# A change to a kernel

A Trainium2 kernel in raw Bass. Each change is traced through the code before it is run; then its result is given, and at the end why.

## The inputs

From the reference program:

~~~python
D_MODEL = 1024
BATCH = 1
SEQ = 512
DEPTH = 1
DEC_BATCH = 8
DEC_SEQ = 4
PAST_LEN = 2048
PAGE_SIZE = 128
CONV_W = D_MODEL // 2
CONV_K = 3
HEAD_DIM = 64
N_HEADS = (D_MODEL // 2) // HEAD_DIM
N_KV = 2
GROUP = N_HEADS // N_KV
ATT_W = N_HEADS * HEAD_DIM
KV_W = N_KV * HEAD_DIM
WINDOW = 128
Q_BLOCK = WINDOW
ATT_SCALE = HEAD_DIM ** -0.5
N_BRANCH = 2
IN_W = 3 * CONV_W + ATT_W + 2 * KV_W + N_BRANCH * D_MODEL
N_EXPERTS = 32
TOP_K = 4
D_FF = D_MODEL
SWIGLU_ALPHA = 1.702
SWIGLU_LIMIT = 7.0
MOE_BLOCK = 128
PLE_DIM = 256
RMS_EPS = 1e-5
kernel_name = "hybrid_gated_conv_swa_moe_step"
_drawn_inputs = setup_inputs
def setup_inputs(seed: int = 0) -> dict:
    key = jax.random.key(seed)
    ks = jax.random.split(key, 32)
    f32 = jnp.float32
    wb = min(WINDOW, PAST_LEN)
    nrm = lambda k, shape, s: jax.random.normal(k, shape, f32) * s
    gain = lambda k, shape: 1.0 + 0.01 * jax.random.normal(k, shape, f32)
    return {
        "x_prompt": nrm(ks[0], (BATCH, SEQ, D_MODEL), 1.0),
        "x_sample": nrm(ks[1], (DEC_BATCH, DEC_SEQ, D_MODEL), 1.0),
        "state_conv": nrm(ks[2], (DEPTH, DEC_BATCH, CONV_K - 1, CONV_W), 0.5),
        "cache_k": nrm(ks[3], (DEPTH, DEC_BATCH, wb, N_KV, HEAD_DIM), 1.0),
        "cache_v": nrm(ks[4], (DEPTH, DEC_BATCH, wb, N_KV, HEAD_DIM), 1.0),
        "p_prompt": nrm(ks[5], (DEPTH, BATCH, SEQ, PLE_DIM), 1.0),
        "p_sample": nrm(ks[6], (DEPTH, DEC_BATCH, DEC_SEQ, PLE_DIM), 1.0),
        "g_mix": gain(ks[7], (DEPTH, D_MODEL)),
        "w_in": nrm(ks[8], (DEPTH, D_MODEL, IN_W), D_MODEL ** -0.5),
        "conv_w": nrm(ks[9], (DEPTH, CONV_K, CONV_W), CONV_K ** -0.5),
        "sinks": nrm(ks[10], (DEPTH, N_HEADS), 0.5),
        "w_branch": nrm(ks[11], (DEPTH, N_BRANCH, CONV_W, D_MODEL), CONV_W ** -0.5),
        "w_out": nrm(ks[12], (DEPTH, D_MODEL, D_MODEL), D_MODEL ** -0.5),
        "g_ffn": gain(ks[13], (DEPTH, D_MODEL)),
        "w_router": nrm(ks[14], (DEPTH, D_MODEL, N_EXPERTS), D_MODEL ** -0.5),
        "b_router": nrm(ks[15], (DEPTH, N_EXPERTS), 0.01),
        "w_up": nrm(ks[16], (DEPTH, N_EXPERTS, D_MODEL, 2 * D_FF), D_MODEL ** -0.5),
        "b_up": nrm(ks[17], (DEPTH, N_EXPERTS, 2 * D_FF), 0.01),
        "w_down": nrm(ks[18], (DEPTH, N_EXPERTS, D_FF, D_MODEL), D_FF ** -0.5),
        "b_down": nrm(ks[19], (DEPTH, N_EXPERTS, D_MODEL), 0.01),
        "g_ple": gain(ks[20], (DEPTH, D_MODEL)),
        "w_ple_gate": nrm(ks[21], (DEPTH, D_MODEL, D_MODEL), D_MODEL ** -0.5),
        "w_ple": nrm(ks[22], (DEPTH, PLE_DIM, D_MODEL), PLE_DIM ** -0.5),
        "g_final": gain(ks[23], (D_MODEL,)),
    }
def setup_inputs(seed=0):
    import zlib
    import numpy as np
    out = dict(_drawn_inputs(seed))
    spreads = {}
    factors = {'b_up': 8.0, 'b_down': 8.0, 'g_ple': 200.0, 'g_final': 196.224}
    for name, (base, spread) in spreads.items():
        noise = np.random.default_rng([zlib.crc32(name.encode()), seed]).standard_normal(out[name].shape)
        drawn = base * np.exp(spread * noise) if base else spread * noise
        out[name] = __import__('jax').numpy.asarray(drawn.astype(out[name].dtype))
    for name, factor in factors.items():
        out[name] = (out[name] * factor).astype(out[name].dtype)
    return out
~~~

## The kernel

This version passes the check below. Parts that the changes do not touch are left out, as marked.

~~~python
import math
from contextlib import ExitStack
import numpy as np
import concourse.bass as bass
from concourse import mybir
F32 = mybir.dt.float32
F32R = mybir.dt.float32r
I32 = mybir.dt.int32
U32 = mybir.dt.uint32
ALU = mybir.AluOpType
ACT = mybir.ActivationFunctionType
AX_X = mybir.AxisListType.X
P = 128
D = 1024
# ... lines 15 to 18 left out
T = SEQ + TS
NT = 5
# ... lines 21 to 33 left out
NEXP, TOPK = 32, 4
# ... lines 35 to 39 left out
SLOPE = [2.0 ** (-8.0 * (h + 1) / NH) for h in range(NH)]
CH = 2048
PP_ORDER = [0, 4, 1, 2, 3]
PP_BANK = [2, 1, 4, 1, 4]
BIAS_SLOT = [3, 0, 3, 3, 3]
GATE_SLOT = [1, 0, 1, 0, 1]
RAW_MIX = 4
SPL_MIX = 2
SETS = 3
CAP = 32 * SETS
LAPS = (T - 1) // CAP
LB = 256
Z_CHUNKS = 9
PAIRS = 4
BR_CHUNKS = 3 * PAIRS
WO_CHUNKS = 4
KH = KT // 2
WO_OF = [[0, 2], [1, 3]]
ORDER = [4, 0, 1, 2, 3]
AT = [ORDER.index(i) for i in range(NT)]
NM = Z_CHUNKS + BR_CHUNKS + WO_CHUNKS
UPC, DNC = 8, 4
BLK = UPC + DNC
PEEL = 6
SMALL = (2, 3)
SCAP, SBANKS = 64, 2
SPIN = 3
STASH = 7
MAXOVER = (T * TOPK - NEXP) // CAP
NB = NEXP + MAXOVER
ROWS_DUMP = T + P
KROWS = 1024
PLE_CHUNKS = 4
def tiles_after(c):
# ... lines 74 to 80 stand in the diff
def build(nc, A, O):
    with ExitStack() as ctx:
        def sem(name):
            return ctx.enter_context(nc.semaphore(name))
        SB0 = (nc.sbuf_base + 31) // 32 * 32
        nc.alloc_sbuf_tensor("slab", [P, 212800 // 4], F32)
        def at(name, shape, dt, off):
            n = int(np.prod(shape[1:])) * 4
            assert off + n <= 212800, (name, off + n)
            return nc.alloc_sbuf_tensor_at(name, shape, dt, offset=SB0 + off)
        CB = CH * 4
        raw2 = [at(f"raw_pair{q}", [P, 2 * CH], F32, 2 * q * CB) for q in range(BLK // 2)]
        raw = [raw2[s // 2][:, CH * (s % 2):CH * (s % 2) + CH] for s in range(BLK)]
        wh = [at(f"wh{s}", [P, CH], F32R, (4 + s if s < 2 else 10) * CB) for s in range(3)]
        wl = [at(f"wl{s}", [P, CH], F32R, (6 + s if s < 2 else 11) * CB) for s in range(3)]
        XA, XB = 8 * CB, 10 * CB
        R0 = 12 * CB
        R1 = R0 + 2 * KT * T * 4
        R2 = R1 + 2 * KT * T * 4
        RC = R2 + 39680
        aTh = at("aTh", [P, KT, T], F32R, R0)
        aTl = at("aTl", [P, KT, T], F32R, R0 + KT * T * 4)
        yTh = at("yTh", [P, 2 * CT, T], F32R, R1)
        yTl = at("yTl", [P, 2 * CT, T], F32R, R1 + KT * T * 4)
        xin = at("xin", [P, NT, D], F32, R1)
        brow = at("brow", [NEXP, 3 * D], F32, R1 + NT * D * 4)
        bhi = at("bhi", [NEXP, 3 * D], F32R, XA)
        blo = at("blo", [NEXP, 3 * D], F32R, XB)
        ckrow = at("ckrow", [P, NSEQ, P], F32, XA + 12288)
        ksT = at("ksT", [P, NSEQ, P], F32, XB)
        vc = at("vc", [P, NSEQ, P], F32, XB + 12288)
        Ss = at("Ss", [P, 2, 160], F32, XB + 4096)
        PsT = at("PsT", [P, 2, P], F32, XB + 5376)
# ... lines 114 to 164 left out
        before = at("before", [P, NT, NEXP], F32, off); off += (NT * NEXP * 4 + 31) // 32 * 32
# ... lines 166 to 210 left out
        bd3 = at("bd3", [3 * NEXP, D], F32R, R2 + 13824)
# ... lines 212 to 214 left out
        gT3 = at("gT3", [3 * NEXP, T], F32R, R0 + 30944)
# ... lines 216 to 228 left out
        yl = at("yl", [P, D], F32R, R0 + 12288)
# ... lines 230 to 271 left out
        sst = small("sst", [P, 2, 8])
# ... lines 273 to 292 left out
        ps = nc.alloc_psum_tensor("ps", [P, 8, 512], F32)
# ... lines 294 to 306 left out
        x_in = [sem(f"x_in{i}") for i in range(NT)]
# ... lines 308 to 401 left out
        y_done = sem("y_done")
        y_side = sem("y_side")
# ... lines 404 to 407 left out
        pair_sum = sem("pair_sum")
        y_add = sem("y_add")
# ... lines 410 to 430 left out
        sq_in = sem("sq_in")
# ... lines 432 to 452 left out
        def _(sp):
            for i in range(NT):
                src = A["x_prompt"][0, P * i:P * i + P] if i < 4 else A["x_sample"].rearrange("n t d -> (n t) d")
                sp.dma_start(xin[0:ROWS[i], i, :], src).then_inc(x_in[i], 16)
# ... lines 457 to 604 left out
            body(STASH + 1, False)
            sp.dma_start(gpc[:], A["g_ple_cols"]).then_inc(gf_in, 16)
            sp.dma_start(gate_r[0][:], A["w_ple_chunks"][1]).then_inc(ple_in, 16)
            with sp.Fori(STASH + 2, end) as i:
                body(i, False)
            e_prev = sp.value_load(tabE[0:1, bass.ds(nb - 1, 1)], min_val=0, max_val=NEXP - 1)
            for l in range(DNC):
                sp.wait_ge(tiles_done, TB + 12 * nb - 16 + l + 1)
                sp.dma_start(raw[l][:], one(w_dn, bass.ds(e_prev, 1), l)).then_inc(landed[l], 16)
            sp.wait_ge(xh_done, nb)
            for g in range(3):
                sp.dma_start(bd3[NEXP * g:NEXP * g + NEXP].bitcast(F32), bs_dram[:, g % 2, 2 * FF:]).then_inc(bd_in, 16)
            sp.wait_ge(tiles_done, TB + 12 * nb - 11)
            sp.dma_start(gate_r[1][:], A["w_ple_chunks"][2]).then_inc(landed[4], 16)
            sp.wait_ge(tiles_done, TB + 12 * nb - 10)
            sp.dma_start(gate_r[2][:], A["w_ple_chunks"][3]).then_inc(landed[5], 16)
            y_parts = y_dram.rearrange("(k t) d -> t k d", k=TOPK)
            def tile_rows(i):
                rows = slice(P * i, P * i + P)
                sp.dma_start(hq[i][:], h_dram[rows]).then_inc(x_in[i], 16)
                sp.dma_start(yk[i % 2][:, 0:2, :], y_parts[rows, 0:2, :]).then_inc(x_in[i], 16)
                sp.dma_start(yk[i % 2][:, 2:4, :], y_parts[rows, 2:4, :]).then_inc(x_in[i] if i else y_in, 16)
            sp.wait_ge(scattered, 16 * nb - 16)
            tile_rows(0)
            sp.wait_ge(tiles_done, TB + 12 * nb - 7)
            sp.dma_start(gate_r[3][:], A["w_ple_chunks"][4]).then_inc(landed[8], 16)
            sp.wait_ge(tiles_done, TB + 12 * nb)
            tile_rows(1)
            g_final = A["g_final"].rearrange("(a d) -> a d", a=1)
            sp.wait_ge(gsum_done, 1)
            sp.dma_start(gfin[:], A["g_final_rows"]).then_inc(gf4_in, 16)
            sp.wait_ge(y_add, 8)
            tile_rows(2)
# ... lines 638 to 644 stand in the diff
                cols = slice(QD * j, QD * j + QD)
                sp.dma_start(hq[4][TS * j:TS * j + TS], h_dram[SEQ:T, cols]).then_inc(x_in[4], 16)
                sp.dma_start(yk4[TS * j:TS * j + TS], y_parts[SEQ:T, :, cols]).then_inc(x_in[4], 16)
            for i in range(NT - 1):
                dst = O["y_prompt"][0, P * i:P * i + P]
                for hf in range(2):
                    cols = slice(512 * hf, 512 * hf + 512)
                    sp.wait_ge(o_done, 2 * i + hf + 1)
                    sp.dma_start(dst[:, cols], hq[i][:, cols]).then_inc(out_done, 16)
            sp.wait_ge(o_done, 9)
            dst = O["y_sample"].rearrange("n t d -> (n t) d")
            for j in (0, 1):
                sp.dma_start(dst[:, QD * j:QD * j + QD], hq[4][TS * j:TS * j + TS]).then_inc(out_done, 16)
            sp.wait_ge(out_done, 16 * 14)
            sp.wait_ge(kv_out, 16 * 18)
            sp.wait_ge(conv_out, 32)
        @block.gpsimd
        def _(pool):
            nc.gpsimd.memset(upP[:, :, 0:2], 0.0).then_inc(zero_done, 1)
            nc.gpsimd.memset(qbd[:], 0.0).then_inc(zero_done, 1)
            pool.wait_ge(br_in, 32)
            lin_bias = brow[:, 0:2 * FF].rearrange("e (n t) -> e n t", t=2)[:, :, 1]
            nc.gpsimd.tensor_scalar(lin_bias, lin_bias, 1.0, None, ALU.add).then_inc(b_one, 1)
            def rows_from(index, count=CAP):
                nc.gpsimd.indirect_dma_start(xg[0:count], None, m_dram, bass.IndirectOffsetOnAxis(ap=index, axis=0),
                                             bounds_check=T - 1, oob_is_err=False).then_inc(gathered, 16)
            def gather(b):
                nc.gpsimd.tensor_copy(iug[:], rowi[:, bass.ds(b, 1)]).then_inc(pool_set, 1)
                pool.drain()
                rows_from(iug[0:CAP, 0:1])
            def rows_to(index, count=CAP):
                nc.gpsimd.indirect_dma_start(y_dram, bass.IndirectOffsetOnAxis(ap=index, axis=0), yrow[0:count], None,
                                             bounds_check=TOPK * KROWS - 1, oob_is_err=False).then_inc(scattered, 16)
            def scatter(i):
                pool.wait_ge(y_done, i + 1)
                pool.wait_ge(y_side, i + 1)
                nc.gpsimd.tensor_copy(ius[:], dsti[:, bass.ds(i, 1)]).then_inc(pool_set, 1)
                pool.drain()
                rows_to(ius[0:CAP, 0:1])
            pool.wait_ge(rows_out[1], 32)
            pool.wait_ge(rows_out[0], 96)
            pool.wait_ge(row0_step, 2)
            rows_from(iug[0:CAP, 0:1])
            pool.wait_ge(row1_step, 2)
            pool.wait_ge(xh_done, 1)
            rows_from(ius[0:CAP, 0:1])
            pool.wait_ge(tab_done, 1)
            last = pool.value_load(tabN[0:1, 2:3], min_val=NEXP - 1, max_val=NEXP + MAXOVER - 1)
            nb = pool.value_load(tabN[0:1, 1:2], min_val=NEXP - PEEL, max_val=NEXP + MAXOVER - PEEL) + PEEL
            pool.wait_ge(row_step, 11)
            for b in range(2, PEEL + 1):
                pool.wait_ge(xh_done, b)
                count = SCAP if b in SMALL else CAP
                rows_from(rowi[0:count, b:b + 1], count)
                if b == 3:
                    pool.wait_ge(zeroed, 16 * TOPK)
                if b >= 3:
                    if b > 3:
                        pool.wait_ge(scattered, 16 * (b - 3))
                    pool.wait_ge(y_done, b - 2)
                    pool.wait_ge(y_side, b - 2)
                    count = SCAP if b - 3 in SMALL else CAP
                    rows_to(dsti[0:count, b - 3:b - 2], count)
            with pool.Fori(PEEL, last) as i:
                pool.wait_ge(xh_done, i + 1)
                gather(i + 1)
                pool.wait_ge(scattered, 16 * i - 32)
                scatter(i - 2)
            pool.wait_ge(scattered, 16 * nb - 48)
            scatter(nb - 3)
# ... lines 715 to 721 stand in the diff
                    nc.gpsimd.tensor_tensor(y[:, k, :], y[:, k, :], y[:, k + 1, :], ALU.add).then_inc(pair_sum, 1)
        @block.scalar
        def _(act):
            def round_chunk(s, slot, land):
                act.wait_ge(landed[s], land)
                nc.scalar.activation(wh[slot][:], raw[s][:], ACT.Copy).then_inc(rounded, 1)
            def round_mix(c):
                if c >= SPL_MIX:
                    act.wait_ge(tiles_done, tiles_after(c - SPL_MIX))
                round_chunk(c % RAW_MIX, c % SPL_MIX, 16 * mix_uses(c))
            def round_wo(g):
                c = Z_CHUNKS + BR_CHUNKS + g
                if g == 0:
                    act.wait_ge(tiles_done, tiles_after(c - SPL_MIX))
                elif g == 1:
                    act.wait_ge(conv_out, 32)
                elif g == 2:
                    act.wait_ge(tiles_done, tiles_after(c - SPL_MIX - 1))
                else:
                    act.wait_ge(mg_l, KT)
                act.wait_ge(landed[c % RAW_MIX], 16 * mix_uses(c))
                nc.scalar.activation(wo_h[g][:], raw[c % RAW_MIX][:], ACT.Copy).then_inc(rounded, 1)
            def x_stat(i):
                r = ROWS[i]
                act.wait_ge(x_in[i], 16)
                if i:
                    act.wait_ge(ss_done, i)
                nc.scalar.activation(kvT[0:r].rearrange("p a t -> p (a t)")[:, 0:D], xin[0:r, i, :], ACT.Square,
                                     accum_out=ss[0:r, i:i + 1]).then_inc(ss_done, 1)
                act.wait_ge(ss_done, i + 1)
                nc.scalar.activation(std[0:r, i:i + 1], ss[0:r, i:i + 1], ACT.Sqrt, scale=1.0 / D, bias=epsb[0:r, 0:1])\
                  .then_inc(std_done, 1)
            def x_high(i):
# ... lines 755 to 963 left out
            def y_copy(b, chunk_done):
                act.wait_ge(tiles_done, chunk_done)
                if small_block(b):
                    nc.scalar.activation(yrow[0:SCAP, 0:SBANKS * LB].rearrange("p (b n) -> p b n", b=SBANKS),
                                         ps[0:SCAP, 3:3 + SBANKS, 0:LB], ACT.Copy, scale=gcol[0:SCAP, b:b + 1]).then_inc(y_done, 1)
                    return
                nc.scalar.activation(yrow[0:CAP, 0:SETS * LB].rearrange("p (b n) -> p b n", b=SETS), ps[0:CAP, 3:6, 0:LB], ACT.Copy,
                                     scale=gcol[0:CAP, bass.ds(b, 1)]).then_inc(y_done, 1)
# ... lines 972 to 1024 left out
            nc.scalar.activation(gT3[:], slot2(3)[0:3 * NEXP, 0:T], ACT.Copy).then_inc(gs_ev, 1)
# ... lines 1026 to 1033 left out
            def in_square(i):
                w = WF[i]
                act.wait_ge(h_add, i + 1)
                nc.scalar.activation(sqj[:, 0:w], hq[i][:], ACT.Square, accum_out=sst[:, 0, i:i + 1]).then_inc(sq_in, 1)
            def in_std(i):
                act.wait_ge(sq_in, i + 1)
                if i == NT - 1:
                    act.wait_ge(folded, 2)
                src = sst[:, 0, i:i + 1] if i < NT - 1 else ps[:, 7, 0:1]
# ... lines 1043 to 1052 left out
            def out_std(i):
                if i < NT - 1:
                    act.wait_ge(msum, i + 1)
                    src = sst[:, 1, i:i + 1]
# ... lines 1057 to 1063 left out
                  .then_inc(nhi if hf else nhi_half, 1)
            def n_high(i):
                act.wait_ge(ntr, i + 3)
                if i < NT - 1:
                    nc.scalar.activation(nTh[:, i % 2].rearrange("p k n -> p (k n)"), slot2(2), ACT.Copy).then_inc(nhi, 1)
                else:
                    nc.scalar.activation(nS[:].rearrange("p (j b) t -> p b j t", b=2),
                                         slot2(2)[:, 0:KT * TS].rearrange("p (b j t) -> p b j t", b=2, t=TS), ACT.Copy).then_inc(nhi, 1)
            n_high_half(0, 0)
            round_ple(4)
            n_high_half(0, 1)
            in_square(0)
            in_std(0)
            in_square(1)
            n_high_half(1, 0)
            n_high_half(1, 1)
            in_std(1)
            in_square(2)
            in_std(2)
            for i in range(NT):
                act.wait_ge(rinv_in, i + 1)
                for hf in range(2 if i < NT - 1 else 1):
                    act.wait_ge(g_mm, 2 * i + hf + 1)
                    cols = slice(512 * hf, 512 * hf + (512 if i < NT - 1 else QD))
                    nc.scalar.activation(xnb[:, i % 3, cols], slot2(GATE_SLOT[i])[:, cols], ACT.Sigmoid,
                                         scale=rinvt[:, 0, i:i + 1]).then_inc(g_sig, 1)
                if i + 2 < NT:
                    n_high(i + 2)
                if i == NT - 1:
                    out_std(3)
                out_square(i)
                if i < 3:
                    out_std(i)
                if i + 3 < NT:
# ... lines 1098 to 1104 stand in the diff
            for j in (2, 3):
                act.dma_start(O["y_sample"].rearrange("n t d -> (n t) d")[:, QD * j:QD * j + QD], hq[4][TS * j:TS * j + TS])\
                   .then_inc(out_done, 16)
        @block.vector
        def _(dve):
            def split(cnt, s, slot):
                dve.wait_ge(rounded, cnt)
                nc.vector.tensor_tensor(wl[slot][:], raw[s][:], wh[slot][:].bitcast(F32), ALU.subtract)\
                  .then_inc(split_done, 1)
            def split_mix(c):
                split(c + 1, c % RAW_MIX, c % SPL_MIX)
            def split_wo(g):
                c = Z_CHUNKS + BR_CHUNKS + g
                dve.wait_ge(rounded, c + 1)
                nc.vector.tensor_tensor(wo_l[g][:], raw[c % RAW_MIX][:], wo_h[g][:].bitcast(F32), ALU.subtract)\
                  .then_inc(split_done, 1)
            def x_rows(i):
                r = ROWS[i]
                dve.wait_ge(std_done, i + 1)
                nc.vector.reciprocal(rinv[0:r, i:i + 1], std[0:r, i:i + 1]).then_inc(rinv_done, 1)
                dve.wait_ge(rinv_done, i + 1)
                nc.vector.scalar_tensor_tensor(out=xin[0:r, i, :], in0=xin[0:r, i, :], scalar=rinv[0:r, i:i + 1],
                                               in1=gmix[0:r, :], op0=ALU.mult, op1=ALU.mult).then_inc(xn_done, 1)
            def x_low(i):
                dve.wait_ge(th_done, i + 1)
                tok = slice(P * i, P * i + ROWS[i])
                nc.vector.tensor_tensor(aTl[:, :, tok], slot2(X_SLOT[i])[:, 0:KT * ROWS[i]].rearrange("p (k n) -> p k n", k=KT),
                                        aTh[:, :, tok].bitcast(F32), ALU.subtract).then_inc(tl_done, 1)
            nc.vector.memset(epsb[:], EPS).then_inc(pre_dve, 1)
            dve.wait_ge(g_in, 32)
            for i in range(3):
                x_rows(i)
            x_low(0)
# ... lines 1138 to 1592 left out
            def side_rows(b, chunk_done):
                dve.wait_ge(tiles_done, chunk_done)
                if small_block(b):
# ... lines 1596 to 1599 left out
                    ins.then_inc(y_side, 1)
# ... lines 1601 to 1604 left out
                ins.then_inc(y_side, 1)
            def turn_x(dst, b, up_done):
                dve.wait_ge(gathered, 16 * b + 16)
                if up_done is not None:
# ... lines 1609 to 1644 left out
            nb = dve.value_load(tabN[0:1, 1:2], min_val=NEXP - PEEL, max_val=NEXP + MAXOVER - PEEL) + PEEL
            with dve.Fori(PEEL, last) as i:
                body(i, False)
            dve.wait_ge(scattered, 16 * nb - 48)
            side_rows(nb - 3, TB + 12 * nb - 16)
            turn_act(acT, nb - 2)
            nc.vector.tensor_tensor(gpr[:], oneh[:], ev[:].rearrange("p i k -> p (i k)").unsqueeze(2).broadcast_to([P, NT * TOPK, NEXP]),
                                    ALU.mult).then_inc(r_step, 1)
            dve.wait_ge(r_step, b + 20)
            nc.vector.tensor_reduce(gsum[:], gpr[:].rearrange("p (i k) e -> p i e k", k=TOPK), AX_X, ALU.add).then_inc(gsum_done, 1)
            def split_ple(g):
                dve.wait_ge(rounded, NM + g)
                for j in range(KH):
                    cols, k = slice(512 * j, 512 * j + 512), KH * ((g - 1) // 2) + j
                    ins = nc.vector.scalar_tensor_tensor(out=gate_l[g - 1][:, cols], in0=gate_r[g - 1][:, cols], scalar=gpc[:, k:k + 1],
                                                         in1=gate_h[g - 1][:, cols].bitcast(F32), op0=ALU.mult, op1=ALU.subtract)
                ins.then_inc(split_done, 1)
            split_ple(1)
            dve.wait_ge(gs_hi, 1)
            nc.vector.tensor_tensor(gs3[:, :, 2 * NEXP:], gsum[:], gs3[:, :, 0:NEXP].bitcast(F32), ALU.subtract).then_inc(gs_lo, 1)
            dve.wait_ge(pick_in, 1)
            for i in range(NT):
                r = ROWS[i]
                ins = nc.vector.tensor_scalar(Sel[:, P * i:P * i + r], iota[:, 0:r], float(P * i), idxf[:, 0:1], ALU.add, ALU.is_equal)
            ins.then_inc(picked, 1)
            linear(nb - 1)
            swiglu(nb - 1)
            turn_act(acT2, nb - 1)
            dve.wait_ge(scattered, 16 * nb - 32)
            side_rows(nb - 2, TB + 12 * nb - 4)
            split_ple(2)
            split_ple(3)
            added = [0]
# ... lines 1678 to 1685 stand in the diff
                    added[0] += 1
            def add_half(hf, planes):
                cols = slice(512 * hf, 512 * hf + 512)
                for k in planes:
                    dve.wait_ge(*((x_in[0], 48) if k < 2 else (y_in, 16)))
                    if k:
                        dve.wait_ge(y_add, added[0])
                    nc.vector.tensor_tensor(hq[0][:, cols], hq[0][:, cols], yk[0][:, k, cols], ALU.add).then_inc(y_add, 1)
                    added[0] += 1
            def h_half_of(hf):
                cols = slice(512 * hf, 512 * hf + 512)
                dve.wait_ge(y_add, added[0])
                dve.wait_ge(bd_mm, hf + 1)
                nc.vector.tensor_tensor(hq[0][:, cols], ps[:, 2 * BIAS_SLOT[0] + hf, :], hq[0][:, cols], ALU.add)\
                  .then_inc(h_add if hf else h_half, 1)
            dve.wait_ge(tiles_done, TB + 12 * nb)
            for g in range(SETS):
                ins = nc.vector.tensor_scalar(yn[32 * g:32 * g + 32, :], ps[CAP:P, g, 0:LB], gate3[CAP:P, g:g + 1], None, ALU.mult)
            ins.then_inc(yn_done, 1)
            dve.wait_ge(scattered, 16 * nb - 16)
            dve.wait_ge(yh_done, 1)
            two = "p (b n) -> p b n"
            nc.vector.scalar_tensor_tensor(out=yl[0:CAP, 0:2 * LB].rearrange(two, b=2), in0=ps[0:CAP, 0:2, 0:LB], scalar=gate1[0:CAP, 0:1],
                                           in1=yh[0:CAP, 0:2 * LB].bitcast(F32).rearrange(two, b=2), op0=ALU.mult,
                                           op1=ALU.subtract).then_inc(yl_done, 1)
            dve.wait_ge(yh_done, 2)
            nc.vector.scalar_tensor_tensor(out=yl[0:CAP, 2 * LB:3 * LB], in0=ps[0:CAP, 2, 0:LB], scalar=gate1[0:CAP, 0:1],
                                           in1=yh[0:CAP, 2 * LB:3 * LB].bitcast(F32), op0=ALU.mult, op1=ALU.subtract).then_inc(yl_done, 1)
            dve.wait_ge(yh_done, 3)
            nc.vector.tensor_tensor(yl[0:CAP, 3 * LB:], yn[0:CAP], yh[0:CAP, 3 * LB:].bitcast(F32), ALU.subtract).then_inc(yl_done, 1)
            add_half(0, (0, 1))
            add_half(1, (0, 1))
            add_half(0, (2, 3))
# ... lines 1719 to 1725 stand in the diff
                dve.wait_ge(std_in, i + 1)
                nc.vector.reciprocal(rinvt[:, 0, i:i + 1], stdt[:, 0, i:i + 1]).then_inc(rinv_in, 1)
            def n_low_half(i, hf):
                k4 = slice(4 * hf, 4 * hf + 4)
                dve.wait_ge(nhi if hf else nhi_half, i + 1)
                nc.vector.tensor_tensor(nTl[:, i, k4].rearrange("p k n -> p (k n)"), ps[:, 4 + hf, :],
                                        nTh[:, i, k4].bitcast(F32).rearrange("p k n -> p (k n)"), ALU.subtract)\
                  .then_inc(nlo if hf else nlo_half, 1)
            def n_low(i):
                dve.wait_ge(nhi, i + 1)
                flat = "p k n -> p (k n)"
                nc.vector.tensor_tensor(nTl[:, i % 2].rearrange(flat), slot2(2), nTh[:, i % 2].bitcast(F32).rearrange(flat),
                                        ALU.subtract).then_inc(nlo, 1)
            add_half(1, (2, 3))
            n_low_half(0, 0)
            h_half_of(1)
            split_ple(4)
            n_low_half(0, 1)
            add_rows(1)
            h_rows(1)
            in_rinv(0)
            n_low_half(1, 0)
            n_low_half(1, 1)
            add_rows(2)
            h_rows(2)
            in_rinv(1)
            in_rinv(2)
            def out_rinv(i):
                if i < NT - 1:
                    dve.wait_ge(sq_out, 2 * i + 2)
                    nc.vector.tensor_tensor(sst[:, 1, i:i + 1], ss[:, i:i + 1], std[:, i:i + 1], ALU.add).then_inc(msum, 1)
            def out_rows(i):
                if i == 0:
                    dve.wait_ge(gf4_in, 16 * 5)
                dve.wait_ge(std_out, i + 1)
                nc.vector.reciprocal(rinvt[:, 1, i:i + 1], stdt[:, 1, i:i + 1]).then_inc(rinv_out, 1)
                dve.wait_ge(rinv_out, i + 1)
                for hf in range(2 if i < NT - 1 else 1):
                    cols = slice(512 * hf, 512 * hf + (512 if i < NT - 1 else QD))
                    gain = gfin[:, cols] if i < NT - 1 else gfi4[:]
                    nc.vector.scalar_tensor_tensor(out=hq[i][:, cols], in0=hq[i][:, cols], scalar=rinvt[:, 1, i:i + 1],
                                                   in1=gain, op0=ALU.mult, op1=ALU.mult).then_inc(o_done, 1)
            for i in range(NT):
                for hf in range(2 if i < NT - 1 else 1):
                    cols = slice(512 * hf, 512 * hf + (512 if i < NT - 1 else QD))
                    xr, hr = xnb[:, i % 3, cols], hq[i][:, cols]
                    dve.wait_ge(g_sig, 2 * i + hf + 1)
                    nc.vector.tensor_tensor(xr, xr, pp[:, i, cols], ALU.mult).then_inc(g_mul, 1)
                    dve.wait_ge(g_mul, 2 * i + hf + 1)
                    nc.vector.tensor_tensor(hr, hr, xr, ALU.add).then_inc(g_add, 1)
                if i + 2 < NT - 1:
                    n_low(i + 2)
                out_rinv(i)
                if i < 3:
                    out_rows(i)
                if i + 3 < NT:
                    add_rows(i + 3)
# ... lines 1783 to 1789 stand in the diff
        @block.tensor
        def _(pe):
            mmul = nc.tensor.matmul
            def three(out, ah, al, bh, bl, first, last):
                mmul(out, ah, bh, start=first, stop=False)
                mmul(out, ah, bl, start=False, stop=False)
                return mmul(out, al, bh, start=False, stop=last)
            def hold(n, out):
                for _ in range(n):
                    nc.tensor.transpose(out, ident[:], ident[:])
            pe.wait_ge(zero_done, 2)
            blank = qbd[:].rearrange("p n x -> p (n x)")
            for _ in range(8):
                mmul(ps[:, 7, 0:256], blank[:, 0:P], blank, start=True, stop=True)
            pe.wait_ge(g_in, 32)
            def x_turn(i):
                r = ROWS[i]
                pe.wait_ge(xn_done, i + 1)
                if i == 3:
                    pe.wait_ge(tl_done, 3)
                for k in range(KT):
                    ins = nc.tensor.transpose(slot2(X_SLOT[i])[:, r * k:r * k + r], xin[0:r, i, P * k:P * k + P], ident[0:r, 0:r])
                ins.then_inc(tr_done, 1)
            def first_half(u, b):
                w_h = wh[0][:].rearrange("p (k n) -> p k n", k=KT)
                w_l = wl[0][:].rearrange("p (k n) -> p k n", k=KT)
                for k in range(KT):
                    lh, ll = w_h[:, k, P * u:P * u + P], w_l[:, k, P * u:P * u + P]
                    ins = three(ps[:, 2 * u + b, 0:HALF], lh, ll, aTh[:, k, HALF * b:HALF * b + HALF],
                                aTl[:, k, HALF * b:HALF * b + HALF], k == 0, k == KT - 1)
                return ins
            for i in range(3):
                x_turn(i)
# ... lines 1823 to 1832 left out
            def project(c, slots, tiles=(0, 1), between=()):
# ... lines 1834 to 1837 left out
                for u in tiles:
                    slots(u)
                    out = slot2(slot_of(c, u))
                    for k in range(KT):
                        lh, ll = w_h[:, k, P * u:P * u + P], w_l[:, k, P * u:P * u + P]
                        for w, a in ((lh, aTh), (lh, aTl), (ll, aTh)):
                            for b in range(2):
                                ins = mmul(out[:, 512 * b:512 * b + HALF], w, a[:, k, HALF * b:HALF * b + HALF],
                                           start=(k == 0 and a is aTh and w is lh),
                                           stop=(k == KT - 1 and w is ll), skip_group_check=False)
# ... lines 1848 to 1987 left out
            for dp in range(PAIRS):
# ... lines 1989 to 1999 left out
                for u in range(2):
                    pe.wait_ge(sig_g, 4 * dp + 2 * (u + 1))
                    for r in range(2):
                        out = slot2(2 * u + r)
                        for k in range(CT):
                            lh, ll = w_h[:, CT * r + k, P * u:P * u + P], w_l[:, CT * r + k, P * u:P * u + P]
                            for w, y in ((lh, yTh), (lh, yTl), (ll, yTh)):
                                for b in range(2):
                                    ins = mmul(out[:, 512 * b:512 * b + HALF], w, y[:, CT * r + k, HALF * b:HALF * b + HALF],
                                               start=(k == 0 and w is lh and y is yTh), stop=(k == CT - 1 and w is ll))
# ... lines 2010 to 2026 left out
            def sample_out():
# ... lines 2028 to 2030 left out
                for k in range(KT):
                    for part in (wo_h, wo_l):
                        for j in range(4):
                            w = part[WO_OF[k // KH][j // 2]][:].bitcast(F32).rearrange("p (k n) -> p k n", k=KH)
                            ins = mmul(ps[TS * j:TS * j + TS, 0, 0:QD], mS[:, k, :],
                                       w[:, k % KH, QD * (j % 2):QD * (j % 2) + QD],
                                       start=(k == 0 and part is wo_h), stop=(k == KT - 1 and part is wo_l))
# ... lines 2038 to 2062 left out
            def fold_sums(part, out):
                for j in range(4):
                    ins = mmul(out[TS * j:TS * j + TS], fold[:], part, start=True, stop=True)
                ins.then_inc(folded, 1)
# ... lines 2067 to 2090 left out
            def sample_sums():
                pe.wait_ge(ss_done, NT + 1)
                fold_sums(ss[:, 4:5], ps[:, 5, 0:1])
            p_h = pl_h[:].rearrange("p (k n) -> p k n", k=2)
            p_l = pl_l[:].rearrange("p (k n) -> p k n", k=2)
            def project_ple(m, halves=(0, 1)):
# ... lines 2097 to 2099 left out
                if i == NT - 1:
                    for k in halves:
                        for w in (p_h, p_l):
                            for j in range(4):
                                ins = mmul(ps[TS * j:TS * j + TS, PP_BANK[m], 0:QD], pS[:, k, :],
                                           w[:, k, QD * j:QD * j + QD].bitcast(F32),
                                           start=(k == 0 and w is p_h), stop=(k == 1 and w is p_l))
# ... lines 2107 to 2246 left out
            def body(i, first, late=False):
# ... lines 2248 to 2266 left out
                else:
                    pe.wait_ge(y_done, i - 1)
                    pe.wait_ge(y_side, i - 1)
# ... lines 2270 to 2280 left out
            nb = pe.value_load(tabN[0:1, 1:2], min_val=NEXP - PEEL, max_val=NEXP + MAXOVER - PEEL) + PEEL
            with pe.Fori(PEEL, STASH) as i:
                body(i, False)
            body(STASH, False)
            with pe.Fori(STASH + 1, end) as i:
                body(i, False, True)
            pe.wait_ge(lin_done, SETS * nb)
            pe.wait_ge(gs_lo, 1)
            for i in range(NT):
                r = ROWS[i]
                ins = nc.tensor.transpose(slot2(3)[0:3 * NEXP, P * i:P * i + r], gs3[0:r, i, :].bitcast(F32), ident[0:r, 0:r])
            ins.then_inc(gs_tr, 1)
            pe.wait_ge(ah_done, nb)
            for c in range(DNC):
                pe.wait_ge(landed[c], 16 * used[c] + (32, 48)[c // 2] if c % 2 else 16 * (used[c] - lead[c]) + 16 * nb + 16)
                down_chunk(acT2, c, c, 0)
            def bias_rows(t):
                if t >= 2:
                    pe.wait_ge(h_add, 1 if t == 2 else t)
                if t == NT - 1:
                    for j in range(4):
                        mmul(ps[TS * j:TS * j + TS, 6, 0:QD], gT3[:, SEQ:T].bitcast(F32),
                             bd3[:, QD * j:QD * j + QD].bitcast(F32), start=True, stop=False)
                    return
                for n in range(2):
                    mmul(ps[:, 2 * BIAS_SLOT[t] + n, :], gT3[:, P * t:P * t + P], bd3[:, 512 * n:512 * n + 512], start=True, stop=False)
            def last_rows(t):
                if t == NT - 1:
                    for y in (yh, yl):
                        for j in range(4):
                            ins = mmul(ps[TS * j:TS * j + TS, 6, 0:QD], Sel[0:CAP, SEQ:T].bitcast(F32),
                                       y[0:CAP, QD * j:QD * j + QD].bitcast(F32), start=False, stop=(y is yl))
                    ins.then_inc(bd_mm, 1)
                    return
# ... lines 2315 to 2320 stand in the diff
                    if t == 0 and n == 0:
                        ins.then_inc(bd_mm, 1)
                ins.then_inc(bd_mm, 1)
            def n_turn(i):
                pe.wait_ge(h_add, i + 1)
                pe.wait_ge(nlo, i)
                for k in range(WF[i] // P):
                    if i == 1 and k == 4:
                        ins.then_inc(ntr, 1)
                    ins = nc.tensor.transpose(slot2(2)[:, P * k:P * k + P], hq[i][:, P * k:P * k + P], ident[:])
                ins.then_inc(ntr, 1)
                if i == 1:
                    for _ in range(FILL1):
                        mmul(ps[:, 2 * GATE_SLOT[1], :], gT3[:, 0:P], bd3[:, 0:512], start=True, stop=True)
            def n_turn_half(hf):
                pe.wait_ge(h_add if hf else h_half, 1)
                for k in range(4 * hf, 4 * hf + 4):
                    ins = nc.tensor.transpose(slot2(2)[:, P * k:P * k + P], hq[0][:, P * k:P * k + P], ident[:])
                ins.then_inc(ntr, 1)
            def gates_of(i):
                r = ROWS[i]
                if i == NT - 1:
                    pe.wait_ge(nhi, i + 1)
                    pe.wait_ge(g_sig, 2 * (i - 1))
                    for k in range(KT):
                        for part in (gate_h, gate_l):
                            for j in range(4):
                                w = part[2 * (k // KH) + j // 2][:].bitcast(F32).rearrange("p (k n) -> p k n", k=KH)
                                ins = mmul(ps[TS * j:TS * j + TS, 2 * GATE_SLOT[i], 0:QD], nS[:, k, :],
                                           w[:, k % KH, QD * (j % 2):QD * (j % 2) + QD],
                                           start=(k == 0 and part is gate_h), stop=(k == KT - 1 and part is gate_l))
                    ins.then_inc(g_mm, 1)
                    return
                if i > 1:
                    pe.wait_ge(nlo, i + 1)
                if i == 1:
                    pe.wait_ge(h_add, 2)
                elif i:
                    pe.wait_ge(g_sig, 2 * (i - 1))
                for at_g, g in enumerate((0, 2, 1, 3) if i else range(4)):
                    if i == 0:
                        pe.wait_ge(split_done, NM + g + 1)
                    w_h = gate_h[g][:].rearrange("p (k n) -> p k n", k=KH)
                    w_l = gate_l[g][:].rearrange("p (k n) -> p k n", k=KH)
                    if i < 2 and g % 2 == 0:
                        pe.wait_ge(nlo if g else nlo_half, i + 1)
                    for j in range(KH):
                        k = KH * (g // 2) + j
                        ins = three(ps[:, 2 * GATE_SLOT[i] + g % 2, :], nTh[:, i % 2, k, :], nTl[:, i % 2, k, :],
                                    w_h[:, j, :], w_l[:, j, :], k == 0, k == KT - 1)
                    if g >= 2:
                        ins.then_inc(g_mm, 1)
                    if i == 0 and g == 0:
                        n_turn_half(1)
                    if at_g == (1 if i else 3) and i + 1 < NT:
                        if i == 0:
# ... lines 2377 to 2382 stand in the diff
            pe.wait_ge(gs_ev, 1)
            pe.wait_ge(bd_in, 48)
            pe.wait_ge(picked, 1)
            bias_rows(0)
            last_rows(0)
            pe.wait_ge(yl_done, 3)
            bias_rows(1)
            last_rows(1)
            for _ in range(FILL):
                mmul(ps[:, 2 * GATE_SLOT[0], :], gT3[:, 0:P], bd3[:, 0:512], start=True, stop=True)
            pe.wait_ge(yl_done, 3)
# ... lines 2394 to 2402 stand in the diff
    "y_prompt": (1, SEQ, D), "y_sample": (NSEQ, TDEC, D), "conv_prompt": (1, 1, 2, CW), "conv_sample": (1, NSEQ, 2, CW),
    "k_prompt": (1, 1, WIN, NKV, HD), "v_prompt": (1, 1, WIN, NKV, HD),
    "k_sample": (1, NSEQ, WIN, NKV, HD), "v_sample": (1, NSEQ, WIN, NKV, HD),
}
def kernel(**inputs):
    import concourse.bacc as bacc
    from concourse.bass_utils import run_bass_kernel_spmd
    a = {k: np.asarray(v) for k, v in inputs.items()}
    arrays = {k: np.ascontiguousarray(a[k]) for k in (
        "x_prompt", "x_sample", "state_conv", "cache_k", "cache_v", "p_prompt", "p_sample", "sinks", "g_ffn",
        "w_router", "b_router", "b_up", "b_down", "g_final")}
    w_in, w_br, w_out = a["w_in"][0], a["w_branch"][0], a["w_out"][0]
    head = np.arange(NH * HD).reshape(NKV, GRP, HD).transpose(1, 0, 2).reshape(-1)
    q0, k0, g0 = 3 * CW, 3 * CW + NH * HD, 3 * CW + NH * HD + 2 * NKV * HD
    rng = np.arange(256)
    cols = [k0 + rng] + [q0 + head[:256], q0 + head[256:]] + [b + rng for b in (CW, CW + 256, 2 * CW, 2 * CW + 256, 0, 256)]
    def chunk(w, c):
        return w[:, c].reshape(KT, P, 256).transpose(1, 0, 2).reshape(P, CH)
    mix = [chunk(w_in, c) for c in cols]
    for dp in range(PAIRS):
        mix += [chunk(w_in, g0 + D * r + 256 * dp + rng) for r in range(2)]
        mix.append(chunk(np.concatenate([w_br[0], w_br[1][head]]), 256 * dp + rng))
    def quarter(w, kh, ch):
        return w[512 * kh:512 * kh + 512, 512 * ch:512 * ch + 512].reshape(KH, P, 512).transpose(1, 0, 2).reshape(P, CH)
    mix += [quarter(w_out, kh, ch) for ch in range(2) for kh in range(2)]
    arrays["w_mix"] = np.ascontiguousarray(np.stack(mix))
    ple = [a["w_ple"][0].reshape(2, P, D).transpose(1, 0, 2).reshape(P, CH)]
    ple += [quarter(a["w_ple_gate"][0], kh, ch) for kh in range(2) for ch in range(2)]
    arrays["w_ple_chunks"] = np.ascontiguousarray(np.stack(ple))
    arrays["w_up_pairs"] = np.ascontiguousarray(
        a["w_up"][0].reshape(NEXP, UPC // 2, 2, P, CH).transpose(0, 1, 3, 2, 4).reshape(NEXP, UPC // 2, P, 2 * CH))
    arrays["w_down_pairs"] = np.ascontiguousarray(
        a["w_down"][0].reshape(NEXP, DNC // 2, 4, P, D).transpose(0, 1, 3, 2, 4).reshape(NEXP, DNC // 2, P, 2 * CH))
# ... lines 2436 to 2491 left out
~~~

## The check

Each version is built for the chip and then run in the instruction-level simulator with its race detector on. The run must end, and the outputs must be finite and agree with the reference within bounds. A version can fail by a data race, a semaphore race, a deadlock, NaN or inf, wrong values, a read of memory that it has not written, or a refusal by the build. The simulator fills memory that was never written with NaN and refuses most reads of bytes that still belong to an earlier tile. The race detector takes semaphore waits and drains, with what follows from them, as order. Queue order serves between TensorE's matmuls and transposes, except in the row-tile case below; on another engine it does not order a compute instruction's write after an earlier compute instruction's read, whatever the distance. It also counts as data races, when nothing orders them, two engines on one PSUM bank and 32-partition quadrant, reads included; two matmuls from different row tiles of one tiling mode into one bank and quadrant; and two Pool instructions in which different Q7 cores both read or both write the same 16 partitions, the cores being counted from each operand's start partition. A wait on an engine's compute instruction covers its earlier compute instructions. Most reads of SBUF or PSUM bytes last written under another tensor's name are refused, padding included.

## Change 1, to the kernel above

~~~diff
--- before.py
+++ after.py
@@ -74,7 +74,8 @@
     return 2 * (c + 1)
 TB = tiles_after(Z_CHUNKS + BR_CHUNKS - 1) + NT
 ROUT = 8
-FILL = 14
+FILL0 = 8
+FILL = 8
 FILL1 = 5
 X_SLOT = [0, 1, 2, 2, 3]
 R0S = 5
@@ -638,7 +639,7 @@
             for j in range(4):
                 cols = slice(QD * j, QD * j + QD)
                 sp.dma_start(gfi4[TS * j:TS * j + TS], g_final[:, cols].broadcast_to([TS, QD])).then_inc(gf4_in, 16)
-            sp.wait_ge(y_add, 10)
+            sp.wait_ge(y_add, 12)
             tile_rows(3)
             sp.wait_ge(gs_lo, 1)
             for j in range(4):
@@ -715,7 +716,8 @@
             pool.wait_ge(scattered, 16 * nb - 32)
             scatter(nb - 2)
             pool.wait_ge(scattered, 16 * nb - 16)
-            for i in range(1, NT):
+            pool.wait_ge(y_add, 12)
+            for i in range(2, NT):
                 y = yk[i % 2] if i < NT - 1 else yk4
                 pool.wait_ge(x_in[i], 64 if i < NT - 1 else 144)
                 for k in (0, 2):
@@ -1098,7 +1100,7 @@
                     in_square(i + 3)
                 if i == 0:
                     in_std(3)
-                if i == 3:
+                if i == 2:
                     in_std(4)
             out_std(4)
             act.wait_ge(o_done, 9)
@@ -1678,8 +1680,11 @@
             def add_rows(i):
                 w = WF[i]
                 y = yk[i % 2] if i < NT - 1 else yk4
-                for k in range(0, TOPK, 2):
-                    dve.wait_ge(pair_sum, 2 * (i - 1) + k // 2 + 1)
+                for k in range(0, TOPK, 1 if i == 1 else 2):
+                    if i == 1:
+                        dve.wait_ge(x_in[1], 64)
+                    else:
+                        dve.wait_ge(pair_sum, 2 * (i - 2) + k // 2 + 1)
                     if k:
                         dve.wait_ge(y_add, added[0])
                     nc.vector.tensor_tensor(hq[i][:], hq[i][:], y[:, k, 0:w], ALU.add).then_inc(y_add, 1)
@@ -1719,7 +1724,7 @@
             h_half_of(0)
             def h_rows(i):
                 w = WF[i]
-                dve.wait_ge(y_add, 2 * i + 8)
+                dve.wait_ge(y_add, 2 * i + 10)
                 dve.wait_ge(bd_mm, i + 2)
                 nc.vector.tensor_tensor(hq[i][:], slot2(BIAS_SLOT[i])[:, 0:w], hq[i][:], ALU.add).then_inc(h_add, 1)
             def in_rinv(i):
@@ -1783,7 +1788,7 @@
                     h_rows(i + 3)
                 if i == 0:
                     in_rinv(3)
-                if i == 3:
+                if i == 2:
                     in_rinv(4)
             out_rows(3)
             out_rows(4)
@@ -2315,6 +2320,9 @@
                 for n in range(2):
                     for y in (yh, yl):
                         if t == 0:
+                            if n == 0 and y is yl:
+                                for _ in range(FILL0):
+                                    mmul(ps[:, 4, :], gT3[:, 0:P], bd3[:, 0:512], start=True, stop=True)
                             pe.wait_ge(yh_done if y is yh else yl_done, 2 * n + 1)
                         ins = mmul(ps[:, 2 * BIAS_SLOT[t] + n, :], Sel[0:CAP, P * t:P * t + P], y[0:CAP, 512 * n:512 * n + 512],
                                    start=False, stop=(y is yl))
@@ -2377,6 +2385,9 @@
                             bias_rows(2)
                             last_rows(2)
                         n_turn(i + 1)
+                        if i == 3:
+                            pe.wait_ge(sq_in, NT)
+                            fold_sums(sst[:, 0, 4:5], ps[:, 7, 0:1])
                         if i and i + 2 < NT:
                             bias_rows(i + 2)
                             last_rows(i + 2)
@@ -2394,9 +2405,6 @@
             n_turn_half(0)
             for i in range(NT):
                 gates_of(i)
-                if i == 3:
-                    pe.wait_ge(sq_in, NT)
-                    fold_sums(sst[:, 0, 4:5], ps[:, 7, 0:1])
             pe.wait_ge(sq_out, 9)
             fold_sums(ss[:, 4:5], ps[:, 7, 8:9])
 OUTS = {
~~~

### Trace

1. The hunks, in order.
   - `FILL` goes from 14 to 8, and `FILL0 = 8` is new.
   - SP: the wait before `tile_rows(3)` goes from `y_add` 10 to 12.
   - Pool: `pool.wait_ge(y_add, 12)` is added, and pair sums start at tile 2 (`yk`, `pair_sum`).
   - ACT: `in_std(4)` moves from loop trip 3 to trip 2.
   - DVE `add_rows`: tile 1 adds four planes directly after `x_in[1]` 64; later tiles use `pair_sum` with the index shifted by one tile.
   - `h_rows` waits on `2 * i + 10`.
   - DVE: `in_rinv(4)` moves to trip 2.
   - PE `last_rows(0)`: eight filler matmuls write `ps[:, 4, :]`.
   - PE: the fold of `sst[:, 0, 4:5]` into `ps[:, 7, 0:1]` moves into `gates_of(3)`, after `n_turn(4)`.

2. `y_add` counts. The four `add_half` calls give 2+2+2+2 = 8. `add_rows(1)` now gives 9 to 12, tile 2 gives 13 and 14, tile 3 gives 15 and 16, tile 4 gives 17 and 18. `h_rows` waits 12, 14, 16, 18 for i = 1 to 4. They match. All increments come from DVE, so no other engine can meet one of these waits.

3. `pair_sum` counts. Pool now produces 1, 2 for tile 2, then 3, 4 and 5, 6. `add_rows` waits `2 * (i - 2) + k // 2 + 1`: tile 2 gives 1, 2; tile 3 gives 3, 4; tile 4 gives 5, 6. Exact.

4. Are the bytes of tile 1 present for the direct adds? `x_in[1]` takes 16 at the start, then three DMAs in `tile_rows(1)` (`hq[1]` and two of `yk[1]`). The total is 64, so `dve.wait_ge(x_in[1], 64)` is the full count, as the Trainium skill's DMA page requires. In the chain on `hq[1]`, each k > 0 waits `y_add, added[0]`: 9, 10, 11.

5. Reuse of `yk[1]`. SP loads tile 3 there after `y_add` 12, which is the last read of plane 3 by `add_rows(1)`. Pool no longer touches `yk[1]` for tile 1. Its sums for tile 3 wait `x_in[3]` 64. `yk[0]` for tile 2 is refilled after `y_add` 8, the last `add_half` read. Nothing is overwritten early.

6. Can Pool's new wait close a cycle? Pool has already issued every scatter. DVE reaches 12 through `add_rows(1)`, which needs `x_in[1]` from SP. SP's `tile_rows(1)` waits only `tiles_done`. Nothing on that path needs `pair_sum`. No cycle.

7. The moved fold. In `gates_of(3)` the order is g = 0, 2, 1, 3, and at_g = 1 runs `n_turn(4)` (h_add 5, nlo 4), then waits `sq_in` 5. `in_square(4)` is in ACT trip 1 after `out_std(1)` and needs `h_add` 5. That is DVE trip 1's `h_rows(4)`, on `bd_mm` 6 from `last_rows(4)` in PE's `gates_of(2)`. PE passed that point already. ACT trip 2's `in_std(4)` waits `folded` 2, and PE needs only `g_sig` 4 and trip 1 work to get there. ACT's `n_high(4)` waits `ntr` 7 from the same `n_turn(4)`. DVE trip 2's `in_rinv(4)` waits `std_in` 5 and holds back nothing that PE needs for the fold. It terminates.

8. The fold's bank. Bank 7 is half of slot 3. Its last reader is `h_rows(3)`, which gives `h_add` 4, and PE has waited `h_add` 5. Tile 4's bias uses bank 6. The gate sums of tile 3 sit in banks 0 and 1, so the fold's `start=True` clears no bits of them. The later fold at `ps[:, 7, 8:9]` waits `sq_out` 9, after `in_std(4)` on ACT. `in_std(3)` and then `in_std(4)` keep `std_in` in tile order. Sound.

9. The fillers: operands. `gT3` is covered by `pe.wait_ge(gs_ev, 1)` and `bd3` by `bd_in` 48, both ahead of `bias_rows(0)`. `[96,128]` against `[96,512]` in F32R is the shape that `FILL` uses. The open bias group of tile 0 is in banks 6 and 7, so `start=True` in bank 4 leaves it alone.

10. Who last used bank 4? `y_copy` reads `ps[0:CAP, 3:6, 0:LB]`, that is banks 3, 4 and 5, and the last call is for block nb-2. The final block nb-1 goes to banks 0 to 2 (`down_chunk(acT2, c, c, 0)`, read as `ps[0:CAP, 0:2, ...]`). The remaining rows CAP:P of block nb-2 are evacuated on DVE by `side_rows(nb - 2, TB + 12 * nb - 4)`. Its operand lines are left out, but the final block's counterpart reads `ps[CAP:P, g, 0:LB]` for its three banks. So for nb-2 bank 4, quadrant 3, is a DVE read. Is each reader ordered before the fillers?

11. The ACT reader. The fillers come after `pe.wait_ge(yh_done, 1)` for n = 0, y = yh. `yh_done` comes from ACT for the last block, and `y_copy(nb-2)` should precede it on that queue. Covered, as far as the printed part shows.

12. The DVE reader. The fillers stand before `pe.wait_ge(yl_done, 1)`, the DVE wait that would have covered `side_rows(nb-2)`. The PE waits ahead of them include these.
    - `gs_lo` 1 and `picked` 1 come from DVE, but before `linear(nb - 1)`, so before `side_rows(nb-2)`.
    - `lin_done` and `ah_done` belong to the activation of block nb-1, whose `turn_act(acT2, nb - 1)` also precedes `side_rows(nb-2)`.
    - `bd_in` follows SP's `xh_done`, which is earlier still.
    - The body's `pe.wait_ge(y_side, i - 1)` reaches at most nb-2 on the last trip, which covers blocks up to nb-3.

    `side_rows(nb-2)` would be `y_side` nb-1, and no printed PE wait asks for it.

13. Could `yh_done` carry it through ACT? Pool's `scatter(nb-2)` waits `y_side` nb-1, so an ACT wait on `scattered` 16·nb-16 would carry it. The waits before `yh` are in lines left out. DVE takes its own `dve.wait_ge(scattered, 16 * nb - 16)` just before `dve.wait_ge(yh_done, 1)`, which would be needless if `yh_done` already implied it. So the printed lines show no order.

14. Was bank 4 safe before the change? Its first PE use after the blocks was `n_turn_half(0)` into slot 2 (banks 4, 5), behind `h_half` 1. That comes from DVE's `h_half_of(0)`, long after `side_rows(nb-2)`. The old `FILL` used bank 2 behind `yl_done` 3. The fillers are the first access to bank 4 without such a wait. The Trainium skill's PSUM page makes two engines on one bank and quadrant a collision, and the check counts it as a race.

15. Weighing. The counting, the tile 1 adds, the moved fold and the moved statistics all hold. The weak place is `mmul(ps[:, 4, :], ...)` before `yl_done`: a PE write of bank 4, quadrant 3, against DVE's `side_rows(nb-2)` read, with no printed semaphore between them. Only an unseen ACT wait before `yh` could close it. The forecast is a data race on PSUM bank 4, with some doubt left for those hidden lines.

Verdict before the run: it fails with a data race (chance of passing: 38 in 100).

### Result

The version failed with a data race.

~~~text
PsumBankConflict: PSUM bank conflict (core 0): PE WRITE(ps) and the earlier DVE READ(ps) both use PSUM bank 4, partitions 96-127, and nothing orders them: the earlier instruction is DVE instruction #1561 and engine PE is only synchronized with DVE instructions through #1559.
Prior Instruction I-3152 : DVE TensorScalarPtr out=[dt.float32@yrow_146_set+33536:[[1024, 32], [1, 256]]] in=[dt.float32@ps_set+395264:[[4096, 32], [1, 256]], dt.float32@gside_252_set:R[DVE_tmp_3157][[165, 32], [1, 1]]] op0=AluOpType.mult reverse0=False op1=AluOpType.bypass reverse1=False apply_transpose=False is_tensor_scalar_addr=False is_scalar_tensor_tensor=False is_tensor_tensor_scan=False negate_second_output=False 
Current Instruction I-8216 :  PE Matmult out=[dt.float32@ps_set+2048:[[4096, 128], [1, 512]]] in=[dt.float32r@bd3_166_set:[[1024, 96], [1, 512]], dt.float32r@gT3_170_set:[[544, 96], [1, 128]]] start_tensor_calc=True stop_tensor_calc=True tile_size=(128, 128) tile_position=(0, 0) 
~~~

## Trying a fix

Step 12 found this fault: the DVE read #1561 is the block nb-2 evacuation of bank 4, partitions 96-127, while PE is synchronized with DVE only through #1559. The fillers need `side_rows(nb - 2)`, whose increment makes `y_side` nb-1, ahead of them.

~~~diff
--- before.py
+++ after.py
@@ -2322,4 +2322,5 @@
                         if t == 0:
                             if n == 0 and y is yl:
+                                pe.wait_ge(y_side, nb - 1)
                                 for _ in range(FILL0):
                                     mmul(ps[:, 4, :], gT3[:, 0:P], bd3[:, 0:512], start=True, stop=True)
~~~

Each `side_rows` call adds one to `y_side`, so nb-1 is reached after block nb-2, and the counted instruction likely closes its three reads. DVE needs only finished down tiles and an earlier scatter to get there, so no cycle appears. The ACT read of bank 4 should lie before `yh_done`. A fault hidden behind this first stop, in the moved fold or the tile 1 adds, remains the main risk. Chance of passing: 84 in 100.

The patched version passed the check.

The run bears out that the missing order was DVE's; no chip ran the patched version. The wait cures the fault. All eight fillers stay, but they no longer overlap `side_rows(nb - 2, ...)`; issuing them after the first `yl_done` wait was another place. "DVE needs only finished down tiles and an earlier scatter" is false: `dve.wait_ge(gs_hi, 1)` and `dve.wait_ge(pick_in, 1)` precede it too. The three reads were a guess at left-out lines.

## Why change 1 failed

The rule comes from the check: two engines on one PSUM bank and 32-partition quadrant must be ordered, reads included. Such order has to reach the reading instruction itself; a wait on an earlier one of the same engine does not. Before the change, `h_half`, a later DVE increment, protected the bank at its first printed PE use after the blocks.

On a chip (not run) the same missing order allows a `PSUM_COLLISION`, or fillers that overwrite rows not yet read, which `rows_to` would then scatter.

The trace in hindsight. The forecast was right, and by the real cause. Steps 10, 12 and 14 decided it. Recounted: `y_add` 12 to 18, `pair_sum` 1 to 6, `ntr` 7, `bd_mm` 6, `x_in[1]` 64 all hold. Step 6 says too much with "waits only `tiles_done`": SP's queue also waits `scattered` 16·nb-16 before `tile_rows(0)`, but Pool's earlier scatters meet that wait, so its conclusion stands.

Steps 10, 11 and 13 rested on left-out lines. The message settles 10 and 13: the reader is DVE, and `yh_done` does not carry its order to PE. The pass fits step 11: the patched version adds no wait on `y_done`, and the printed waits behind `y_side` nb-1 reach `y_done` only to nb-2. The place of `y_copy(nb - 2)` in ACT's queue stands in left-out lines. The trace named no second fault, and none showed: the patched version keeps the other edits.

To carry over. When matmuls such as these fillers are added in a PSUM bank, find the last read and the last write of that bank by each other engine in the quadrants that the matmuls write. Check that the waits ahead of the first matmul cover those very instructions, not only earlier ones on the same engine.
